# A change to a kernel

A Trainium2 kernel in raw Bass. Each change is traced through the code before it is run; then its result is given, and at the end why.

## The inputs

From the reference program:

~~~python
D_MODEL = 1024
BATCH = 1
SEQ = 2048
DEPTH = 1
DEC_BATCH = 8
DEC_SEQ = 8
PAST_LEN = 4096
PAGE_SIZE = 128
MIX_WIDTH = D_MODEL
ATT_HEADS = 8
ATT_KV_HEADS = 2
ATT_HEAD_DIM = 64
ATT_GROUP = ATT_HEADS // ATT_KV_HEADS
WINDOW = 128
ATT_BLOCK = WINDOW
ATT_SCALE = ATT_HEAD_DIM ** -0.5
ML_HEADS = 4
ML_V_DIM = 128
ML_QK_DIM = 64
ML_CHUNK = 64
ML_SCALE = ML_QK_DIM ** -0.5
D_FF = 2816
CONV_W = 3
EPS = 1e-6
ATT_Q_W = ATT_HEADS * ATT_HEAD_DIM
ATT_KV_W = ATT_KV_HEADS * ATT_HEAD_DIM
ML_QK_W = ML_HEADS * ML_QK_DIM
ML_V_W = ML_HEADS * ML_V_DIM
IN_WIDTH = ATT_Q_W + 2 * ATT_KV_W + 2 * ML_QK_W + 2 * ML_V_W + 2 * ML_HEADS
kernel_name = "hymba_swa_sink_mlstm_convffn_step"
_drawn_inputs = setup_inputs
def setup_inputs(seed: int = 0) -> dict:
    key = jax.random.key(seed)
    ks = jax.random.split(key, 24)
    f32 = jnp.float32
    nrm = lambda k, shape, s: jax.random.normal(k, shape, f32) * s
    b_gates = jnp.concatenate([
        nrm(ks[11], (DEPTH, ML_HEADS), 0.1),
        3.0 + nrm(ks[12], (DEPTH, ML_HEADS), 0.5)], axis=-1)
    return {
        "x_prompt": nrm(ks[0], (BATCH, SEQ, D_MODEL), 1.0),
        "x_sample": nrm(ks[1], (DEC_BATCH, DEC_SEQ, D_MODEL), 1.0),
        "cache_attn_k": nrm(ks[2], (DEPTH, DEC_BATCH, WINDOW, ATT_KV_HEADS, ATT_HEAD_DIM), 1.0),
        "cache_attn_v": nrm(ks[3], (DEPTH, DEC_BATCH, WINDOW, ATT_KV_HEADS, ATT_HEAD_DIM), 1.0),
        "state_mlstm_C": nrm(ks[4], (DEPTH, DEC_BATCH, ML_HEADS, ML_V_DIM, ML_QK_DIM), 0.1),
        "state_mlstm_n": nrm(ks[5], (DEPTH, DEC_BATCH, ML_HEADS, ML_QK_DIM), 0.1),
        "state_mlstm_m": nrm(ks[6], (DEPTH, DEC_BATCH, ML_HEADS), 1.0),
        "cache_ffn_conv": nrm(ks[7], (DEPTH, DEC_BATCH, CONV_W - 1, D_FF), 1.0),
        "norm_mix_w": 1.0 + nrm(ks[8], (DEPTH, D_MODEL), 0.02),
        "w_in": nrm(ks[9], (DEPTH, D_MODEL, IN_WIDTH), D_MODEL ** -0.5),
        "b_gates": b_gates,
        "q_norm_w": 1.0 + nrm(ks[13], (DEPTH, ATT_HEAD_DIM), 0.02),
        "k_norm_w": 1.0 + nrm(ks[14], (DEPTH, ATT_HEAD_DIM), 0.02),
        "sinks": nrm(ks[15], (DEPTH, ATT_HEADS), 0.5),
        "ml_norm_w": 1.0 + nrm(ks[16], (DEPTH, ML_V_W), 0.02),
        "w_out": nrm(ks[17], (DEPTH, MIX_WIDTH, D_MODEL), MIX_WIDTH ** -0.5),
        "norm_ffn_w": 1.0 + nrm(ks[18], (DEPTH, D_MODEL), 0.02),
        "w_ffn_in": nrm(ks[19], (DEPTH, D_MODEL, 2 * D_FF), D_MODEL ** -0.5),
        "conv_w": nrm(ks[20], (DEPTH, CONV_W, D_FF), CONV_W ** -0.5),
        "conv_b": nrm(ks[21], (DEPTH, D_FF), 0.02),
        "w_down": nrm(ks[22], (DEPTH, D_FF, D_MODEL), D_FF ** -0.5),
    }
def setup_inputs(seed=0):
    import zlib
    import numpy as np
    out = dict(_drawn_inputs(seed))
    spreads = {}
    factors = {'q_norm_w': 8.0,
     'k_norm_w': 2.9,
     'sinks': 64.0,
     'ml_norm_w': 6.984,
     'norm_ffn_w': 2.904,
     'conv_b': 5.636}
    for name, (base, spread) in spreads.items():
        noise = np.random.default_rng([zlib.crc32(name.encode()), seed]).standard_normal(out[name].shape)
        drawn = base * np.exp(spread * noise) if base else spread * noise
        out[name] = __import__('jax').numpy.asarray(drawn.astype(out[name].dtype))
    for name, factor in factors.items():
        out[name] = (out[name] * factor).astype(out[name].dtype)
    return out
~~~

## The kernel

This version passes the check below. Parts that the changes do not touch are left out, as marked.

~~~python
from contextlib import ExitStack
import concourse.bass as bass
from concourse import mybir
F32 = mybir.dt.float32
F32R = mybir.dt.float32r
ALU = mybir.AluOpType
ACT = mybir.ActivationFunctionType
AX = mybir.AxisListType.X
P = 128
D = 1024
KC = D // P
SEQ = 2048
NT = SEQ // P
SB, ST = 8, 8
NS = SB * ST
HQ, HKV, HD = 8, 2, 64
GQ = HQ // HKV
WIN = 128
MH, MQK, MV = 4, 64, 128
MVE = MV + 1
FF = 2816
# ... lines 22 to 27 left out
ATT_W = HQ * HD + 2 * HKV * HD
QW = HQ * HD
KVW = HKV * HD
# ... lines 31 to 52 left out
def wait(eng, sem, value):
    if isinstance(value, int) and value <= 0:
        return
    eng.wait_ge(sem, value)
class Steps:
    def __init__(self, sem, per=1):
        self.sem, self.per = sem, per
    def mark(self, ins):
        ins.then_inc(self.sem, 1)
    def wait(self, eng, tile, step=None):
        step = self.per - 1 if step is None else step
        wait(eng, self.sem, self.per * tile.n + step + 1)
# ... lines 65 to 67 left out
    def mark(self, dma, tile):
        dma.then_inc(self.sems[tile.p], 16)
    def wait(self, eng, tile):
        wait(eng, self.sems[tile.p], 16 * self.per * (tile.h + 1))
# ... lines 72 to 75 left out
class Stage:
# ... lines 77 to 80 left out
    def twin(self, name, shape):
        at = (self.nc.sbuf_base + 31) // 32 * 32
        raw = self.sb(f"{name}_raw", shape)
        return raw, self.nc.alloc_sbuf_tensor_at(f"{self.tag}_{name}_lo", shape, F32R, offset=at)
    def sem(self, name):
        self.sems.append(self.nc.alloc_semaphore(name=f"{self.tag}_{name}"))
        return self.sems[-1]
# ... lines 88 to 94 left out
class Weight:
    def __init__(self, keep, name, width, gates=0):
# ... lines 97 to 99 left out
        raw = keep.sb(f"{name}_raw", [P, KC * width])
        self.raw = raw[:, :].rearrange("p (c n) -> p c n", c=KC)
        self.lo_buf = keep.nc.alloc_sbuf_tensor_at(f"{keep.tag}_{name}_lo", [P, KC * width], F32R, offset=at)
        self.lo = self.lo_buf[:, :].rearrange("p (c n) -> p c n", c=KC)
        self.landed = [keep.sem(f"{name}_landed{n}") for n in range(KC // 2)]
        self.gates_landed = keep.sem(f"{name}_gates_landed")
    def load(self, sp, src):
        for c in range(KC):
            sp.dma_start(self.raw[:, c, 0:self.main], src[c * P:(c + 1) * P, :]).then_inc(self.landed[c // 2], 16)
    def load_gates(self, sp, src):
        sp.dma_start(self.raw[:, :, self.main:self.width], src.rearrange("(c p) n -> p c n", p=P)).then_inc(self.gates_landed, 16)
    def use(self, k, name):
        self.hi_buf = k.sb(f"{name}_hi", [P, KC * self.width], F32R)
        self.hi = self.hi_buf[:, :].rearrange("p (c n) -> p c n", c=KC)
        self.sems(k, name)
    def use_over(self, k, offset):
        self.hi_buf = k.nc.alloc_sbuf_tensor_at(f"{k.tag}_next_hi", [P, KC * self.width], F32R, offset=offset)
        self.hi = self.hi_buf[:, :].rearrange("p (c n) -> p c n", c=KC)
# ... lines 118 to 124 stand in the diff
            act.wait_ge(self.landed[c // 2], 32)
            at = slice(0, self.main)
            nc.scalar.activation(self.hi[:, c, at], self.raw[:, c, at], ACT.Copy).then_inc(self.rounded, 1)
    def subtract(self, nc, dve, chunks=range(KC)):
        for c in chunks:
            dve.wait_ge(self.rounded, c + 1)
# ... lines 131 to 141 stand in the diff
        nc.scalar.activation(self.hi[:, :, at], self.raw[:, :, at], ACT.Copy).then_inc(self.gates_rounded, 1)
    def subtract_gates(self, nc, dve):
        at = slice(self.main, self.width)
        dve.wait_ge(self.gates_rounded, 1)
# ... lines 146 to 152 stand in the diff
        self.proj = ahead.steps("ml_proj", ML_G)
        self.z_ready = ahead.steps("ml_z_ready", ML_G)
        self.os = ahead.sb("os", [P, 4, HD])
        self.os_out = ahead.sem("os_out")
        self.gz = ahead.sb("gz", [P, 2, NT + 1, MH])
# ... lines 158 to 168 left out
    def project_hi(self, nc, pe, bank, c):
        if c == 0:
            self.h_in.wait(pe, Tile(0, 0))
        pe.wait_ge(self.w.rounded, c + 1)
        at = slice(c * P, (c + 1) * P)
        for part in range(2):
            for g in range(ML_G):
                nc.tensor.matmul(bank[g][:, :], self.hh[:, 0, part, at], self.w.hi[:, c, g * ML_GW:(g + 1) * ML_GW],
# ... lines 177 to 186 stand in the diff
            if c == KC - 1:
                self.proj.mark(ins_)
    def keep_z(self, nc, act, bank, g):
        t = Tile(0, 0)
        self.proj.wait(act, t, g)
        self.z_ready.mark(nc.scalar.activation(self.z[:, 0, g * ML_GW:(g + 1) * ML_GW], bank[g][:, :], ACT.Copy))
def store_os(sp, o_dram, start):
    for kv in range(HKV):
# ... lines 195 to 201 left out
class Rooms:
    def __init__(self, nc, base):
        self.nc, self.base, self.end = nc, base, 0
    def room(self, size):
        self.end += size
        return self.end - size
# ... lines 208 to 211 left out
class OutStart:
    def __init__(self, nc, k, base):
# ... lines 214 to 222 left out
        chunks = lambda a: a[:, :].rearrange("p (c n) -> p c n", c=KC)
# ... lines 224 to 246 left out
    def load_x(self, sp, p, ins):
        src = ins["x_sample"].rearrange("b t d -> (b t) d") if p.sample else ins["x_prompt"][0, p.row:p.row + P, :]
# ... lines 249 to 253 left out
    def round_w(self, nc, act, chunks):
        for c in chunks:
            act.wait_ge(self.w_landed[c // 2], 32)
            nc.scalar.activation(self.w_hi[:, c, :], self.raw_of(c), ACT.Copy).then_inc(self.w_rounded, 1)
    def split_w(self, nc, dve, chunks):
        for c in chunks:
            dve.wait_ge(self.w_rounded, c + 1)
            nc.vector.tensor_tensor(self.w_lo[:, c, :], self.raw_of(c), self.w_hi[:, c, :].bitcast(F32), ALU.subtract).then_inc(self.w_ready, 1)
# ... lines 262 to 282 left out
class Constants:
    def __init__(self, nc, C, ins, k):
        self.nc, self.C, self.ins = nc, C, ins
# ... lines 286 to 289 left out
    def load(self, sp):
        nc, C, ins, landed = self.nc, self.C, self.ins, self.landed
        for dst, src in (
            (C["q_norm"], ins["q_norm_w"][0:1, :].partition_broadcast(P)),
            (C["k_norm"], ins["k_norm_w"][0:1, :].partition_broadcast(P)),
            (C["ml_norm"], ins["ml_norm_w"][0:1, :].partition_broadcast(P)),
            (C["gate_bias"], ins["b_gates"][0:1, :].partition_broadcast(P)),
        ):
            sp.dma_start(dst[:, :], src).then_inc(landed, 16)
# ... lines 299 to 301 left out
        with nc.allow_non_contiguous_dma(reason="a few gate biases and sinks"):
            sp.dma_start(C["sink_rows"][0:GQ, :], ins["sinks"][0, :].rearrange("(k j) -> j k", j=GQ)).then_inc(landed, 16)
# ... lines 304 to 312 left out
        nc, C = self.nc, self.C
# ... lines 314 to 319 left out
        nc, C = self.nc, self.C
# ... lines 321 to 340 left out
def attention(nc, block, k, C, bank, ins, outs, h_dram, o_dram, w, start, load_ahead):
    with ExitStack() as ctx:
        k.ctx = ctx
        const = Constants(nc, C, ins, k)
        next_w = start.w
# ... lines 346 to 364 left out
        qn = k.sb("qn", [P, QW])
# ... lines 366 to 379 left out
        ck = k.sb("ck", [P, SB, KVW])
        cv = k.sb("cv", [P, SB, KVW])
        ckT = k.sb("ckT", [P, SB, WIN + ST])
        vnew = k.sb("vnew", [ST, SB, KVW])
        qTs = k.sb("qTs", [P, SB, GQ * ST])
        mask_s = k.sb("mask_s", [P, WIN + ST])
        sink_s = k.sb("sink_s", [P, HKV])
# ... lines 387 to 391 left out
        kn_s = k.sb("kn_s", [NS, KVW])
# ... lines 393 to 402 left out
        z_ready = k.steps("z_ready", 2)
# ... lines 404 to 410 left out
        gates_kept = k.steps("gates_kept")
        qk_turned = k.steps("qk_turned", 2)
        q_kept = k.steps("q_kept")
        k_kept = k.steps("k_kept")
# ... lines 415 to 420 left out
        p_kept_v = k.steps("p_kept_v", 2)
# ... lines 422 to 428 left out
        samp = Tile(0, NT)
        gz = start.gz
        g_pe, g_dve, g_act, g_out = (k.sem(n) for n in ("g_pe", "g_dve", "g_act", "g_out"))
        GR = NT * MH
        row = lambda buf, n: buf[0:GR, n * P:(n + 1) * P]
        g_ig, g_fg, g_nab, g_ef, g_sp = (row(start.rows, n) for n in range(5))
# ... lines 435 to 440 left out
        s_in, sT_done, s_mask, s_keep, s_score, s_dve, s_act, s_turn, s_pv, s_os = (
            k.sem(n) for n in ("s_in", "s_turned", "s_mask", "s_keep", "s_score", "s_dve", "s_act", "s_turn", "s_pv", "s_os"))
# ... lines 443 to 450 left out
        def _(sp):
# ... lines 452 to 477 left out
            def load_caches():
                sp.dma_start(ck[:, :, :], ins["cache_attn_k"][0].rearrange("b s k d -> s b (k d)")).then_inc(s_in, 16)
                sp.dma_start(cv[:, :, :], ins["cache_attn_v"][0].rearrange("b s k d -> s b (k d)")).then_inc(s_in, 16)
                for b_ in range(SB):
                    for cache, out in ((ins["cache_attn_k"], outs["k_sample"]), (ins["cache_attn_v"], outs["v_sample"])):
                        sp.dma_start(out[0, b_, 0:WIN - ST].rearrange("s k d -> s (k d)"),
                                     cache[0, b_, ST:WIN].rearrange("s k d -> s (k d)")).then_inc(s_out, 16)
            def period(t):
                static = isinstance(t.i, int)
# ... lines 487 to 502 left out
            z_ready.wait(sp, samp)
            for b_ in range(SB):
                sp.dma_start(vnew[:, b_, :], z[b_ * ST:(b_ + 1) * ST, samp.p, QW + KVW:ATT_W]).then_inc(s_vnew, 16)
            store_o(Tile(0, NT - 2))
            sp.wait_ge(g_dve, 15)
            sp.dma_start(start.m_dram.rearrange("t (h p) -> (t h) p", h=MH), g_neg).then_inc(g_out, 16)
            sp.dma_start(outs["m_prompt"][0], g_starts[:, GR:GR + MH]).then_inc(g_out, 16)
# ... lines 510 to 513 left out
            for b_ in range(SB):
                sp.dma_start(outs["v_sample"][0, b_, WIN - ST:WIN].rearrange("s k d -> s (k d)"),
                             z[b_ * ST:(b_ + 1) * ST, samp.p, QW + KVW:ATT_W]).then_inc(s_out, 16)
            qk_normed.wait(sp, samp)
            for b_ in range(SB):
                sp.dma_start(outs["k_sample"][0, b_, WIN - ST:WIN].rearrange("s k d -> s (k d)"),
                             kn_s[b_ * ST:(b_ + 1) * ST, :]).then_inc(s_out, 16)
# ... lines 521 to 529 left out
        def _(pe):
            def turn_h(t):
# ... lines 532 to 535 left out
                q_kept.wait(pe, t - 2)
# ... lines 537 to 541 left out
            def project(t, g, chunks=range(KC)):
                r = rows(t)
                lo, hi = ((0, QW), (QW, w.width))[g]
                if g == 0:
                    h_split.wait(pe, t)
                if t.c == 1:
                    z_ready.wait(pe, t - 1, g)
                    if g == 1:
                        gates_kept.wait(pe, t - 1)
                if t.c == 0 and g == 1:
                    pe.wait_ge(w.gates_split, 1)
                for c in chunks:
                    if t.c == 0 and g == 0:
                        pe.wait_ge(w.split, c + 1)
# ... lines 556 to 574 left out
                    ins_ = nc.tensor.transpose(bank[2][:, j * P:j * P + r], qn[0:r, j * P:(j + 1) * P], C["ident"][0:r, 0:r])
                qk_turned.mark(ins_)
                qk_turned.mark(nc.tensor.transpose(bank[3][:, 0:r], kn[0:r, :], C["ident"][0:r, 0:r]))
            def values(t, first=False):
                p_kept_a.wait(pe, t)
                p_kept_v.wait(pe, t)
# ... lines 581 to 589 left out
            def scores(t, first=False):
                if t.c + 2 > NT:
                    q_kept.wait(pe, t)
                if first:
                    q_kept.wait(pe, t)
                    k_kept.wait(pe, t)
                parts = (1,) if first else (0, 1)
                for i in range(2):
                    for hh in range(2):
                        for pr in parts:
                            for kv in range(HKV):
# ... lines 601 to 607 left out
            turn_h(Tile(0, 0))
            project(Tile(0, 0), 0, range(4))
            turn_h(Tile(0, 1))
# ... lines 611 to 658 stand in the diff
                kv, bq = g // 2, g % 2
                part = slice(kv * HD, (kv + 1) * HD)
                for b4 in range(4):
                    ins_ = nc.tensor.matmul(bank[4 + kv][b4 * 32:(b4 + 1) * 32, bq * 256:bq * 256 + WIN + ST],
# ... lines 663 to 693 stand in the diff
            for g in range(4):
                kv, bq = g // 2, g % 2
                for b4 in range(4):
                    nc.tensor.matmul(bank[3][b4 * 32:(b4 + 1) * 32, g * HD:(g + 1) * HD], psT[:, g, b4 * 32:(b4 + 1) * 32],
                                     cv[:, bq * 4 + b4, kv * HD:(kv + 1) * HD], start=True, stop=False)
                for b4 in range(4):
# ... lines 700 to 705 stand in the diff
                r = rows(t)
                x_in.wait(act, t)
                x_var.wait(act, t - 2)
                x_square.wait(act, t - 1)
                x_square.mark(nc.scalar.activation(square[0:r, :], x[0:r, t.p, :], ACT.Square, accum_out=xss[0:r, t.p:t.p + 1]))
            def round_h(t):
# ... lines 712 to 714 left out
                for b in range(2):
                    h_turned.wait(act, t, b)
                    src = h_bank(t, b)[:, :].rearrange("p (c r) -> p c r", c=4)[:, :, 0:r]
                    dst = h_hi[:, t.p, b * 512:(b + 1) * 512].rearrange("p (c r) -> p c r", c=4)[:, :, 0:r]
                    h_rounded.mark(nc.scalar.activation(dst, src, ACT.Copy))
            def keep_z(t, g):
                r = rows(t)
                lo, hi = ((0, QW), (QW, ATT_W))[g]
                proj.wait(act, t, g)
                z_ready.mark(nc.scalar.activation(z[0:r, t.p, lo:hi], bank[g][0:r, 0:hi - lo], ACT.Copy))
            def keep_q(t):
                qk_turned.wait(act, t, 0)
                q_kept.mark(nc.scalar.activation(qT[:, :], bank[2][:, :], ACT.Copy))
            def exps(t):
                for h in range(HQ):
                    if h % 4 == 0:
                        s_stats.wait(act, t, h // 4)
                    ins_ = nc.scalar.activation(s[:, h * 256:(h + 1) * 256], s[:, h * 256:(h + 1) * 256], ACT.Exp,
                                                bias=neg_m[:, h:h + 1], scale=-1.0, accum_out=ssum[:, h:h + 1])
                    if h == 6:
                        s_stats.wait(act, t, 2)
                        nc.scalar.activation(esink[:, :], sink_m[:, :], ACT.Exp)
                    if h % 4 == 3:
                        s_exp.mark(ins_)
            def keep_p(t, first=False):
                for b in range(2):
                    p_turned.wait(act, t, b)
                    parts = slice(1, 2) if first else slice(0, 2)
# ... lines 743 to 748 stand in the diff
            round_h(Tile(0, 0))
            w.round(nc, act, range(2, 4))
            round_h(Tile(0, 1))
            w.round(nc, act, range(4, KC))
# ... lines 753 to 755 left out
            def period(t):
                static = isinstance(t.i, int)
                ahead = not (static and t.c + 2 > NT)
                if ahead:
                    square_x(t + 2)
                keep_z(t + 1, 0)
# ... lines 762 to 791 stand in the diff
            nc.scalar.activation(g_r[3], g_r[0], ACT.Exp, bias=g_neg[:, P - 1:P]).then_inc(g_act, 1)
            for g in range(ML_G):
                start.keep_z(nc, act, bank, g)
        @block.vector
        def _(dve):
# ... lines 797 to 805 left out
            def split_h(t):
                r = rows(t)
                for b in range(2):
                    h_rounded.wait(dve, t, b)
                    src = h_bank(t, b)[:, :].rearrange("p (c r) -> p c r", c=4)[:, :, 0:r]
                    hi = h_hi[:, t.p, b * 512:(b + 1) * 512].rearrange("p (c r) -> p c r", c=4)[:, :, 0:r]
                    dst = h_lo[:, t.p, b * 512:(b + 1) * 512].rearrange("p (c r) -> p c r", c=4)[:, :, 0:r]
                    h_split.mark(nc.vector.tensor_tensor(dst, src, hi.bitcast(F32), ALU.subtract))
            def keep_gates(t):
                r = rows(t)
                z_ready.wait(dve, t, 1)
                gates_kept.mark(nc.vector.tensor_tensor(gz[0:r, :, t.c, :], bank[1][0:r, ATT_W - QW:w.width - QW].rearrange("p (g h) -> p g h", g=2),
# ... lines 818 to 833 left out
            def keep_k(t):
                qk_turned.wait(dve, t, 1)
                k_kept.mark(nc.vector.tensor_copy(kT[:, t.p, :], bank[3][:, 0:P]))
            def keep_p(t, first=False):
                for b in range(2, 4):
# ... lines 839 to 841 left out
                    src = bank[4 + b][:, :].rearrange("p (h a r) -> p h a r", h=2, a=2)[:, :, parts, :]
                    p_kept_v.mark(nc.vector.tensor_copy(dst, src))
# ... lines 844 to 863 left out
                s_stats.mark(nc.vector.tensor_tensor(sink_m[:, :], C["sinks"][:, :], neg_m[:, :], ALU.add))
            def denominators(t):
                s_exp.wait(dve, t)
# ... lines 867 to 879 stand in the diff
                nc.vector.tensor_copy(g_fg, bank[2][0:GR, P:2 * P]).then_inc(g_dve, 1)
                dve.wait_ge(g_dve, 2)
                nc.vector.scalar_tensor_tensor(g_nab, g_fg, -1.0, g_fg, ALU.mult, ALU.min).then_inc(g_dve, 1)
            def local_scans():
                dve.wait_ge(g_act, 2)
                nc.vector.scalar_tensor_tensor(g_lf, g_fg, 0.0, g_sp, ALU.min, ALU.subtract).then_inc(g_dve, 1)
                dve.wait_ge(g_dve, 4)
                nc.vector.tensor_tensor_scan(g_b, C["ones"][0:GR, :], g_lf, 0.0, ALU.mult, ALU.add).then_inc(g_dve, 1)
                nc.vector.tensor_tensor_scan(g_local, g_lf, g_ig, NEG, ALU.add, ALU.max).then_inc(g_dve, 1)
            def tile_scans():
                dve.wait_ge(g_pe, 2)
                nc.vector.tensor_copy(g_ends, bank[4][0:1, 0:2 * GR]).then_inc(g_dve, 1)
                nc.vector.memset(g_starts, 0.0).then_inc(g_dve, 1)
                dve.wait_ge(g_dve, 8)
                by_head = lambda a_: a_.rearrange("o (t h) -> o h t", h=MH)
                for hd in range(MH):
                    nc.vector.tensor_tensor_scan(by_head(g_starts[:, MH:MH + GR])[:, hd], by_head(g_ends[:, 0:GR])[:, hd],
                                                 by_head(g_ends[:, GR:2 * GR])[:, hd], 0.0, ALU.add, ALU.max).then_inc(g_dve, 1)
            def stabilise():
                dve.wait_ge(g_pe, 3)
                nc.vector.tensor_copy(g_start, bank[4][0:GR, 2 * GR:2 * GR + 1]).then_inc(g_dve, 1)
                dve.wait_ge(g_dve, 13)
                nc.vector.scalar_tensor_tensor(g_m, g_b, g_start, g_local, ALU.add, ALU.max).then_inc(g_dve, 1)
                dve.wait_ge(g_dve, 14)
                nc.vector.tensor_tensor(g_neg, g_b, g_m, ALU.subtract).then_inc(g_dve, 1)
                nc.vector.tensor_tensor(g_r[0], g_ig, g_b, ALU.subtract).then_inc(g_dve, 1)
            def decays():
                dve.wait_ge(g_act, 3)
                nc.vector.tensor_scalar(g_diag, C["ident"][0:GR, 0:GR], g_r[1][:, P - 1:P], None, ALU.mult).then_inc(g_dve, 1)
            def keep_gate_cols():
                dve.wait_ge(g_pe, 4)
# ... lines 911 to 916 left out
            w.subtract(nc, dve, range(2))
            split_h(Tile(0, 0))
            norm_x(Tile(0, 1))
            w.subtract(nc, dve, range(2, 4))
            split_h(Tile(0, 1))
            w.subtract(nc, dve, range(4, KC))
# ... lines 923 to 931 left out
            def period(t):
                static = isinstance(t.i, int)
                ahead = not (static and t.c + 2 > NT)
                if ahead:
                    var_x(t + 2)
# ... lines 937 to 944 stand in the diff
                sum_z(t + 1)
                var_z(t + 1)
                if not (static and t.c == 0):
# ... lines 948 to 965 stand in the diff
                src = bank[4 + g // 2][:, (g % 2) * 256:(g % 2) * 256 + WIN + ST]
                ins_ = nc.vector.scalar_tensor_tensor(ss[:, g, :], src, ATT_SCALE, mask_s[:, :], ALU.mult, ALU.add)
            ins_.then_inc(s_dve, 1)
            dve.wait_ge(s_dve, 1)
            nc.vector.reduce_max(stat[:, 0, :], ss[:, :, :], axis=AX).then_inc(s_dve, 1)
            dve.wait_ge(s_dve, 2)
            sink_g = sink_s[:, :].unsqueeze(2).broadcast_to([P, HKV, 2])
            four = lambda a: a.rearrange("p (k b) -> p k b", k=HKV)
            nc.vector.tensor_tensor(four(stat[:, 1, :]), four(stat[:, 0, :]), sink_g, ALU.max).then_inc(s_dve, 1)
# ... lines 975 to 988 stand in the diff
            nc.vector.reciprocal(stat[:, 7, :], stat[:, 6, :]).then_inc(s_dve, 1)
# ... lines 990 to 995 stand in the diff
            nc.vector.tensor_tensor(os_[:, :, :], bank[3][:, 0:4 * HD].rearrange("p (g d) -> p g d", g=4),
                                    stat[:, 7, :].unsqueeze(2).broadcast_to([P, 4, HD]), ALU.mult).then_inc(s_os, 1)
        @block.gpsimd
        def _(pool):
# ... lines 1000 to 1006 left out
            def square_z(t):
                r = rows(t)
                z_ready.wait(pool, t, 1)
# ... lines 1010 to 1015 left out
            def weigh_qk(t):
                r = rows(t)
                z_scaled.wait(pool, t)
                qk_normed.mark(nc.gpsimd.tensor_tensor(
                    qn[0:r, :].rearrange("p (j k d) -> p k j d", k=HKV, d=HD),
                    qu[0:r, 0:QW].rearrange("p (k j d) -> p k j d", k=HKV, d=HD),
                    C["q_norm"][0:r, :].unsqueeze(1).unsqueeze(1).broadcast_to([r, HKV, GQ, HD]), ALU.mult))
                qk_normed.mark(nc.gpsimd.tensor_tensor(
                    key_rows(t)[0:r, :].rearrange("p (h d) -> p h d", d=HD), qu[0:r, QW:QW + KVW].rearrange("p (h d) -> p h d", d=HD),
                    C["k_norm"][0:r, :].unsqueeze(1).broadcast_to([r, HKV, HD]), ALU.mult))
# ... lines 1026 to 1034 left out
            def period(t):
                static = isinstance(t.i, int)
                if not (static and t.c + 2 > NT):
                    rstd_x(t + 2)
                square_z(t + 1)
                keep_v(t)
                rstd_z(t + 1)
                if static and t.c == NT - 1:
                    qk_turned.wait(pool, t)
# ... lines 1044 to 1050 stand in the diff
    slot = [(h % 2) * 2 + h // 2 for h in range(MH)]
    with ExitStack() as ctx:
        k.ctx = ctx
# ... lines 1054 to 1066 left out
        gz = start.gz
# ... lines 1068 to 1088 left out
        h_in, proj, z_ready = start.h_in, start.proj, start.z_ready
# ... lines 1090 to 1116 left out
        samp = Tile(0, ML_SAMPLE_AT)
        last = Tile(0, NT)
# ... lines 1119 to 1300 left out
        def _(pe):
# ... lines 1302 to 1321 left out
                    ins_ = nc.tensor.transpose(qk_bank(t)[:, n * P:n * P + r], z[0:r, t.p, QM + n * P:QM + (n + 1) * P], C["ident"][0:r, 0:r])
# ... lines 1323 to 1348 left out
            def turn_gates():
                inter_kept.wait(pe, samp - 1)
                for n in range(2):
                    ins_ = nc.tensor.transpose(bank[4][0:MH, n * NS:(n + 1) * NS], gz[0:NS, n, NT, :], C["ident"][0:NS, 0:NS])
                sig(ins_, "gates_turned")
            def turn_states(q):
                for n in range(4):
                    b_, j = (4 * q + n) // 2, (4 * q + n) % 2
# ... lines 1357 to 1361 left out
                    ins_ = nc.tensor.transpose(bank[7][:, j * SB:(j + 1) * SB], n0[:, j * P:(j + 1) * P], C["ident"][0:SB, 0:SB])
# ... lines 1363 to 1378 left out
                    nc.tensor.transpose(bank[7][0:NS, n * MH:(n + 1) * MH], R[:, n, :], C["ident"][0:MH, 0:MH])
# ... lines 1380 to 1382 left out
                sig(nc.tensor.transpose(bank[7][0:SB, 16 + MH * SB:16 + MH * SB + MH], sc, C["ident"][0:MH, 0:MH]), "spread")
# ... lines 1384 to 1408 left out
                    ins_ = nc.tensor.transpose(bank[5][0:NS, hd * P:(hd + 1) * P], iT[:, hd, :], C["ident"][:, :])
# ... lines 1410 to 1421 left out
                    ins_ = nc.tensor.transpose(bank[4][:, j * P:(j + 1) * P], CT[:, j, 0:MV], C["ident"][:, :])
# ... lines 1423 to 1477 left out
        def _(act):
# ... lines 1479 to 1486 left out
            def keep_qk(t):
                r = rows(t)
                turned.wait(act, t)
                src = qk_bank(t)[:, :].rearrange("p (n r) -> p n r", r=P)
# ... lines 1491 to 1811 left out
        self.last, self.before = Tile(0, NT), Tile(0, NT - 1)
# ... lines 1813 to 1842 left out
        self.index, self.base, self.pn, self.sample = index, base, prompt, samples > 0
# ... lines 1844 to 1859 left out
KH = KC // 2
# ... lines 1861 to 1867 left out
def late(nc, block, k, first, bank, ident, mhalf, ins, outs, o_dram, x1_dram, h2_dram, conv_cols, halo, ml_end):
    CC = SB * (CW - 1) + CW + 1
# ... lines 1870 to 1952 left out
    FIRST, LAST = (groups[0], 0), (groups[-1], NP - 1)
# ... lines 1954 to 1986 left out
    def b_piece(u, q):
        raw, lo, hi = b_raw[u], b_lo[u], b_hi[u]
# ... lines 1989 to 2010 left out
    def kept_parts(p, b):
# ... lines 2012 to 2015 left out
        for half in range(2):
            lo, hi = max(at_, half * G.H), min(end_, (half + 1) * G.H)
# ... lines 2018 to 2022 left out
    def _(sp):
# ... lines 2024 to 2053 left out
        def load_b(u, i):
            src = ins["w_ffn_in"][0].rearrange("(c p) n -> p c n", p=P)[:, :, i * 2 * P + u * FF:i * 2 * P + u * FF + 2 * P]
# ... lines 2056 to 2069 left out
        def load_next_a(G):
            last = (groups[G.index - 1], NP - 1)
            free = (6, 9, 10, 12, 13, 13, 13) if G.index == 1 else range(7, 14)
            for slot in A_ORDER:
                w_prod(sp, last, free[slot])
                if slot in (A11, A12, A22):
                    part, col = slot != A11, G.base + G.H * (slot == A22)
                    src = h2_dram[:, 0, part * KH:(part + 1) * KH, col:col + G.H]
                else:
                    src = s_slots(G, (S1, S2, S3, S4).index(slot))
# ... lines 2080 to 2132 left out
        for G in groups:
# ... lines 2134 to 2144 left out
            H = groups[G.index + 1]
# ... lines 2146 to 2172 left out
    def _(pe):
# ... lines 2174 to 2203 left out
        def unit(r, u):
            G, i = r
            free = (before(r), 5 + 3, 5 + 4, 3) if u == 0 else (r, 3, 4, 1)
            for n, (a, b, bk) in enumerate(PRODUCTS):
# ... lines 2208 to 2227 left out
                hi, lo = A_hi(a, G), A_lo(a, G)
# ... lines 2229 to 2291 left out
    def _(act):
# ... lines 2293 to 2322 left out
        def round_b(r, u, q):
# ... lines 2324 to 2329 left out
            raw, _, hi = b_piece(u, q)
            nc.scalar.activation(hi, raw, ACT.Copy).then_inc(b_rounded, 1)
        def round_d(r, x):
            w_din(act, r, 15)
            raw, hi, _ = d_parts(r)
# ... lines 2335 to 2342 left out
        def round_act_last(q, x):
            lo, hi = pieces(LAST)[q]
# ... lines 2345 to 2357 left out
        def conv_head(r, x):
# ... lines 2359 to 2363 left out
            nc.scalar.activation(t[:, x, 0:G.TG], whole(G, x), ACT.Identity, scale=cc[:, x, CC - 2:CC - 1],
                                 bias=cc[:, x, CC - 1:CC]).then_inc(t_made, 1)
# ... lines 2366 to 2452 left out
    def _(dve):
# ... lines 2454 to 2477 left out
        def split_b(r, u, q):
# ... lines 2479 to 2482 left out
            raw, lo, hi = b_piece(u, q)
            nc.vector.tensor_tensor(lo, raw, hi.bitcast(F32), ALU.subtract).then_inc(b_split, 1)
        def split_d(r, x):
            w_drnd(dve, r, x)
            raw, hi, lo = d_parts(r)
            nc.vector.tensor_tensor(lo[:, d_half(x)], raw[:, d_half(x)], hi[:, d_half(x)].bitcast(F32), ALU.subtract).then_inc(d_split, 1)
        def split_act(r, x, q=0):
            lo, hi = pieces(r)[q]
            w_arnd(dve, r, 2 * q + x)
            nc.vector.tensor_tensor(act_lo[:, x, lo:hi], t[:, x, lo:hi], act_hi[:, x, lo:hi].bitcast(F32), ALU.subtract).then_inc(act_split, 1)
        def combine(r, u, s):
# ... lines 2494 to 2506 left out
            src = hi_half(G, 0) if s in (0, 1, 3) else dst
# ... lines 2508 to 2582 left out
        def turn_over(G):
            H = groups[G.index + 1]
# ... lines 2585 to 2758 left out
def trunk_step(nc, ins, outs, h_dram, o_dram, x1_dram, h2_dram):
    rows = SB * (CW - 1)
    with ExitStack() as outer:
        def kept(name, shape):
            return outer.enter_context(nc.sbuf_tensor(name, shape, F32))
        ident = kept("ident", [P, P])
        mhalf = kept("mhalf", [P, HQ + HKV])
        bank = [outer.enter_context(nc.psum_tensor(f"bank{b}", [P, 512], F32)) for b in range(8)]
# ... lines 2767 to 2774 left out
        C = constant_buffers(nc, inner)
# ... lines 2776 to 2804 left out
def kernel(**inputs):
# ... lines 2806 to 2820 left out
    h2_dram = nc.dram_tensor("h2_parts", (P, 2, KC, SEQ + NS), F32, kind="Internal").ap()
# ... lines 2822 to 2824 left out
~~~

## The check

Each version is built for the chip and then run in the instruction-level simulator with its race detector on. The run must end, and the outputs must be finite and agree with the reference within bounds. A version can fail by a data race, a semaphore race, a deadlock, NaN or inf, wrong values, a read of memory that it has not written, or a refusal by the build. The simulator fills memory that was never written with NaN and refuses most reads of bytes that still belong to an earlier tile.

## Change 1, to the kernel above

~~~diff
--- before.py
+++ after.py
@@ -118,7 +118,7 @@
         self.hi_offset = offset
         self.sems(k, "next")
     def sems(self, k, name):
-        self.rounded, self.split, self.split_pool = k.sem(f"{name}_rounded"), k.sem(f"{name}_split"), k.sem(f"{name}_split_pool")
+        self.rounded, self.split = k.sem(f"{name}_rounded"), k.sem(f"{name}_split")
         self.gates_rounded, self.gates_split = k.sem(f"{name}_gates_rounded"), k.sem(f"{name}_gates_split")
     def round(self, nc, act, chunks=range(KC)):
         for c in chunks:
@@ -131,11 +131,6 @@
             at = slice(0, self.main)
             nc.vector.tensor_tensor(self.lo[:, c, at], self.raw[:, c, at], self.hi[:, c, at].bitcast(F32),
                                     ALU.subtract).then_inc(self.split, 1)
-    def subtract_pool(self, nc, pool, chunks):
-        for c in chunks:
-            pool.wait_ge(self.rounded, c + 1)
-            nc.gpsimd.tensor_tensor(self.lo[:, c, :], self.raw[:, c, :], self.hi[:, c, :].bitcast(F32),
-                                    ALU.subtract).then_inc(self.split_pool, 1)
     def round_gates(self, nc, act):
         at = slice(self.main, self.width)
         act.wait_ge(self.gates_landed, 16)
@@ -146,7 +141,6 @@
         nc.vector.tensor_tensor(self.lo[:, :, at], self.raw[:, :, at], self.hi[:, :, at].bitcast(F32),
                                 ALU.subtract).then_inc(self.gates_split, 1)
 class MlstmStart:
-    POOL_CHUNKS, DVE_CHUNKS = (1, 4), (0, 2, 3, 5, 6, 7)
     def __init__(self, ahead, m_dram):
         self.w = Weight(ahead, "ml_w", ML_W)
         self.h_in = ahead.landed("ml_h_in")
@@ -177,10 +171,7 @@
                                  start=c == 0 and part == 0, stop=False)
     def project_lo(self, nc, pe, bank, c):
         at = slice(c * P, (c + 1) * P)
-        if c in self.POOL_CHUNKS:
-            pe.wait_ge(self.w.split_pool, self.POOL_CHUNKS.index(c) + 1)
-        else:
-            pe.wait_ge(self.w.split, self.DVE_CHUNKS.index(c) + 1)
+        pe.wait_ge(self.w.split, c + 1)
         for g in range(ML_G):
             ins_ = nc.tensor.matmul(bank[g][:, :], self.hh[:, 0, 0, at], self.w.lo[:, c, g * ML_GW:(g + 1) * ML_GW],
                                     start=False, stop=c == KC - 1)
@@ -611,48 +602,61 @@
             project(Tile(0, 0), 0, range(4, KC))
             project(Tile(0, 0), 1)
             pe.wait_ge(const.built, const.ALL)
+            def turn_gates():
+                for n in range(2):
+                    ins_ = nc.tensor.transpose(bank[2][0:GR, n * P:(n + 1) * P], gz[:, n, 0:NT, :].rearrange("p t h -> p (t h)"), C["ident"][:, :])
+                ins_.then_inc(g_pe, 1)
+            def spread_masks(t):
+                q_kept.wait(pe, t)
+                nc.tensor.matmul(bank[2][:, 256:256 + WIN + ST], C["sel_t"][:, :], C["mask_s8"][:, :], start=True, stop=True)
+                nc.tensor.matmul(bank[2][:, 448:448 + HKV], C["sel_j"][:, :], C["sink_rows"][:, :], start=True, stop=True).then_inc(s_mask, 1)
+            def turn_cache(b):
+                for c in range(4):
+                    ins_ = nc.tensor.transpose(bank[2][:, c * P:(c + 1) * P], ck[:, b * 4 + c, :], C["ident"][:, :])
+                ins_.then_inc(sT_done, 1)
             def period(t):
                 static = isinstance(t.i, int)
+                end = t.c == NT - 1
                 project(t + 1, 0)
                 turn_qk(t)
                 if not (static and t.c == 0):
                     turn_p(t - 1, first=static and t.c == 1, banks=range(2))
+                if end:
+                    spread_masks(t)
+                    turn_gates()
                 project(t + 1, 1, range(4))
                 if not (static and t.c == 0):
                     turn_p(t - 1, first=static and t.c == 1, banks=range(2, 4))
+                if end:
+                    pe.wait_ge(s_in, 32)
+                    pe.wait_ge(g_dve, 2)
+                    pe.wait_ge(s_keep, 2)
+                    turn_cache(0)
                 project(t + 1, 1, range(4, KC))
                 if not (static and t.c + 2 > NT):
                     turn_h(t + 2)
                 if not (static and t.c == 0):
                     values(t - 1, first=static and t.c == 1)
+                if end:
+                    pe.wait_ge(s_keep, 3)
+                    turn_cache(1)
                 scores(t, first=static and t.c == 0)
             tiles_each(period, 0, NT)
             last = Tile(0, NT - 1)
-            for n in range(2):
-                ins_ = nc.tensor.transpose(bank[2][0:GR, n * P:(n + 1) * P], gz[:, n, 0:NT, :].rearrange("p t h -> p (t h)"), C["ident"][:, :])
-            ins_.then_inc(g_pe, 1)
-            pe.wait_ge(s_in, 32)
-            for b in range(2):
-                z_ready.wait(pe, samp, b)
-                if b == 1:
-                    gates_kept.wait(pe, samp)
-                for c in range(4):
-                    ins_ = nc.tensor.transpose(bank[b][:, c * P:(c + 1) * P], ck[:, b * 4 + c, :], C["ident"][:, :])
-                ins_.then_inc(sT_done, 1)
+            z_ready.wait(pe, samp)
+            gates_kept.wait(pe, samp)
+            pe.wait_ge(s_act, 1)
+            for c in range(3):
+                start.project_hi(nc, pe, bank, c)
             qk_normed.wait(pe, samp)
-            pe.wait_ge(g_dve, 2)
             o_ready.wait(pe, last - 1)
             for j in range(GQ):
-                ins_ = nc.tensor.transpose(bank[2][:, j * P:j * P + NS], qn[0:NS, j * P:(j + 1) * P], C["ident"][0:NS, 0:NS])
+                ins_ = nc.tensor.transpose(bank[3][:, j * NS:(j + 1) * NS], qn[0:NS, j * P:(j + 1) * P], C["ident"][0:NS, 0:NS])
             qk_turned.mark(ins_)
-            qk_turned.mark(nc.tensor.transpose(bank[3][:, 0:NS], kn_s[:, :], C["ident"][0:NS, 0:NS]))
+            qk_turned.mark(nc.tensor.transpose(bank[3][:, GQ * NS:(GQ + 1) * NS], kn_s[:, :], C["ident"][0:NS, 0:NS]))
             turn_p(last, banks=range(2))
             turn_p(last, banks=range(2, 4))
-            p_kept_v.wait(pe, last)
-            nc.tensor.matmul(bank[7][:, 0:WIN + ST], C["sel_t"][:, :], C["mask_s8"][:, :], start=True, stop=True)
-            nc.tensor.matmul(bank[7][:, 256:256 + HKV], C["sel_j"][:, :], C["sink_rows"][:, :], start=True, stop=True).then_inc(s_mask, 1)
-            pe.wait_ge(s_keep, 5)
-            pe.wait_ge(s_act, 1)
+            pe.wait_ge(s_keep, 7)
             k_kept.wait(pe, samp)
             p_kept_a.wait(pe, last)
             for g in range(4):
@@ -663,31 +667,33 @@
                                             qTs[part, bq * 4 + b4, :], ckT[part, bq * 4 + b4, :], start=True, stop=True)
             ins_.then_inc(s_score, 1)
             values(last)
-            for c in range(5):
-                start.project_hi(nc, pe, bank, c)
+            start.project_hi(nc, pe, bank, 3)
             pe.wait_ge(g_dve, 6)
+            pe.wait_ge(s_dve, 1)
             for n, src in enumerate((g_b, g_local)):
                 ins_ = nc.tensor.transpose(bank[4][0:1, n * GR:(n + 1) * GR], src[:, P - 1:P], C["ident"][0:GR, 0:GR])
             ins_.then_inc(g_pe, 1)
-            for c in range(5, KC):
+            for c in range(4, 7):
                 start.project_hi(nc, pe, bank, c)
             pe.wait_ge(g_dve, 12)
             nc.tensor.transpose(bank[4][0:GR, 2 * GR:2 * GR + 1], g_starts[:, 0:GR], C["ident"][0:1, 0:1]).then_inc(g_pe, 1)
-            for c in (0, 2, 1, 3):
+            start.project_hi(nc, pe, bank, 7)
+            for c in range(3):
                 start.project_lo(nc, pe, bank, c)
             pe.wait_ge(s_act, 6)
-            pe.wait_ge(s_keep, 7)
+            p_kept_v.wait(pe, last)
             for g in range(4):
                 nc.tensor.transpose(bank[6][:, g * P:(g + 1) * P], ss[:, g, 0:WIN], C["ident"][:, :])
                 ins_ = nc.tensor.transpose(bank[7][0:ST, g * P:(g + 1) * P], ss[:, g, WIN:WIN + ST], C["ident"][:, :])
             ins_.then_inc(s_turn, 1)
-            for c in (5, 4, 6, 7):
+            for c in range(3, 6):
                 start.project_lo(nc, pe, bank, c)
             pe.wait_ge(g_act, 5)
             pe.wait_ge(g_dve, 17)
             for n in range(4):
                 nc.tensor.transpose(bank[5][:, n * GR:(n + 1) * GR], g_r[n], C["ident"][0:GR, 0:GR])
             nc.tensor.matmul(bank[5][:, 4 * GR:5 * GR], C["ones"][0:GR, :], g_diag, start=True, stop=True).then_inc(g_pe, 1)
+            start.project_lo(nc, pe, bank, 6)
             pe.wait_ge(s_dve, 9)
             pe.wait_ge(s_vnew, 16 * SB)
             o_ready.wait(pe, last)
@@ -700,6 +706,7 @@
                     ins_ = nc.tensor.matmul(bank[3][b4 * 32:(b4 + 1) * 32, g * HD:(g + 1) * HD], psnT[:, g, b4 * 32:(b4 + 1) * 32],
                                             vnew[:, bq * 4 + b4, kv * HD:(kv + 1) * HD], start=False, stop=True)
             ins_.then_inc(s_pv, 1)
+            start.project_lo(nc, pe, bank, 7)
         @block.scalar
         def _(act):
             def square_x(t):
@@ -743,6 +750,11 @@
                     dst = pT[:, b * 512:(b + 1) * 512].rearrange("p (h a r) -> p h a r", h=2, a=2)[:, :, parts, :]
                     src = bank[4 + b][:, :].rearrange("p (h a r) -> p h a r", h=2, a=2)[:, :, parts, :]
                     p_kept_a.mark(nc.scalar.activation(dst, src, ACT.Copy))
+            def soft_gates():
+                act.wait_ge(g_dve, 3)
+                nc.scalar.activation(g_ef, g_nab, ACT.Exp).then_inc(g_act, 1)
+                act.wait_ge(g_act, 1)
+                nc.scalar.activation(g_sp, g_ef, ACT.Ln, bias=1.0).then_inc(g_act, 1)
             square_x(Tile(0, 0))
             square_x(Tile(0, 1))
             w.round(nc, act, range(2))
@@ -762,30 +774,27 @@
                 keep_q(t)
                 if not (static and t.c == 0):
                     keep_p(t - 1, first=static and t.c == 1)
+                if t.c == NT - 1:
+                    soft_gates()
                 keep_z(t + 1, 1)
                 if ahead:
                     round_h(t + 2)
                 else:
-                    next_w.round(nc, act, range(3))
+                    next_w.round(nc, act, range(2))
+                    act.wait_ge(sT_done, 2)
+                    nc.scalar.activation(ckT[:, 4:8, 0:WIN], bank[2][:, :].rearrange("p (b s) -> p b s", b=4), ACT.Copy).then_inc(s_act, 1)
+                    next_w.round(nc, act, range(2, 3))
                 exps(t)
             tiles_each(period, 0, NT)
             last = Tile(0, NT - 1)
-            qk_turned.wait(act, samp, 0)
-            src = bank[2][:, :].rearrange("p (j r) -> p j r", j=GQ)[:, :, 0:NS].rearrange("p j (b t) -> p b j t", t=ST)
-            for b_ in range(SB):
-                ins_ = nc.scalar.activation(qTs[:, b_, :].rearrange("p (j t) -> p j t", j=GQ), src[:, b_], ACT.Copy)
-            ins_.then_inc(s_act, 1)
             keep_p(last)
-            act.wait_ge(g_dve, 3)
-            nc.scalar.activation(g_ef, g_nab, ACT.Exp).then_inc(g_act, 1)
-            act.wait_ge(g_act, 1)
-            nc.scalar.activation(g_sp, g_ef, ACT.Ln, bias=1.0).then_inc(g_act, 1)
-            next_w.round(nc, act, range(3, KC))
+            next_w.round(nc, act, range(3, 6))
             act.wait_ge(s_dve, 5)
             for g in range(4):
                 nc.scalar.activation(ss[:, g, :], ss[:, g, :], ACT.Exp, bias=stat[:, 2, g:g + 1],
                                      accum_out=stat[:, 4, g:g + 1]).then_inc(s_act, 1)
             nc.scalar.activation(stat[:, 5, :], stat[:, 3, :], ACT.Exp).then_inc(s_act, 1)
+            next_w.round(nc, act, range(6, KC))
             act.wait_ge(g_dve, 16)
             nc.scalar.activation(g_r[1], g_neg, ACT.Exp, bias=g_start).then_inc(g_act, 1)
             nc.scalar.activation(g_r[2], g_m, ACT.Exp, scale=-1.0).then_inc(g_act, 1)
@@ -867,13 +876,24 @@
                 s_den.mark(nc.vector.tensor_tensor(den[:, :], ssum[:, :], esink[:, :], ALU.add))
                 s_den.wait(dve, t, 0)
                 s_den.mark(nc.vector.reciprocal(rden[:, :], den[:, :]))
+            def keep_masks():
+                dve.wait_ge(s_mask, 1)
+                nc.vector.tensor_copy(mask_s[:, :], bank[2][:, 256:256 + WIN + ST]).then_inc(s_keep, 1)
+                nc.vector.tensor_copy(sink_s[:, :], bank[2][:, 448:448 + HKV]).then_inc(s_keep, 1)
             def keep_cache():
+                dve.wait_ge(sT_done, 1)
+                nc.vector.tensor_copy(ckT[:, 0:4, 0:WIN], bank[2][:, :].rearrange("p (b s) -> p b s", b=4)).then_inc(s_keep, 1)
+            def clear_stats():
                 nc.vector.memset(stat[:, 0, :], 0.0).then_inc(s_keep, 1)
                 nc.vector.memset(stat[:, 1, :], 0.0).then_inc(s_keep, 1)
                 nc.vector.memset(stat[:, 6, :], 0.0).then_inc(s_keep, 1)
-                for b in range(2):
-                    dve.wait_ge(sT_done, b + 1)
-                    nc.vector.tensor_copy(ckT[:, b * 4:(b + 1) * 4, 0:WIN], bank[b][:, :].rearrange("p (b s) -> p b s", b=4)).then_inc(s_keep, 1)
+            def keep_qk_s():
+                qk_turned.wait(dve, samp, 1)
+                k_kept.mark(nc.vector.tensor_copy(ckT[:, :, WIN:WIN + ST], bank[3][:, GQ * NS:(GQ + 1) * NS].rearrange("p (b t) -> p b t", t=ST)))
+                src = bank[3][:, 0:GQ * NS].rearrange("p (j b t) -> p b j t", j=GQ, t=ST)
+                for b_ in range(SB):
+                    ins_ = nc.vector.tensor_copy(qTs[:, b_, :].rearrange("p (j t) -> p j t", j=GQ), src[:, b_])
+                ins_.then_inc(s_keep, 1)
             def local_gates():
                 dve.wait_ge(g_pe, 1)
                 nc.vector.tensor_copy(g_ig, bank[2][0:GR, 0:P]).then_inc(g_dve, 1)
@@ -937,8 +957,13 @@
                 if ahead:
                     norm_x(t + 2)
                 keep_k(t)
+                if t.c == NT - 1:
+                    local_gates()
+                    keep_masks()
                 if not (static and t.c == 0):
                     keep_p(t - 1, first=static and t.c == 1)
+                if t.c == NT - 1:
+                    keep_cache()
                 keep_gates(t + 1)
                 if ahead:
                     split_h(t + 2)
@@ -948,18 +973,14 @@
                     denominators(t - 1)
                     keep_o(t - 1)
                 softmax_stats(t, first=static and t.c == 0)
-                if static and t.c == NT - 1:
-                    local_gates()
-                    keep_cache()
             tiles_each(period, 0, NT)
             last = Tile(0, NT - 1)
-            qk_turned.wait(dve, samp, 1)
-            k_kept.mark(nc.vector.tensor_copy(ckT[:, :, WIN:WIN + ST], bank[3][:, 0:NS].rearrange("p (b t) -> p b t", t=ST)))
+            clear_stats()
+            keep_qk_s()
+            local_scans()
+            next_w.subtract(nc, dve, range(1))
             denominators(last)
             keep_p(last)
-            dve.wait_ge(s_mask, 1)
-            nc.vector.tensor_copy(mask_s[:, :], bank[7][:, 0:WIN + ST]).then_inc(s_keep, 1)
-            nc.vector.tensor_copy(sink_s[:, :], bank[7][:, 256:256 + HKV]).then_inc(s_keep, 1)
             dve.wait_ge(s_score, 1)
             dve.wait_ge(s_keep, 7)
             for g in range(4):
@@ -975,14 +996,12 @@
             dve.wait_ge(s_dve, 3)
             nc.vector.tensor_scalar(stat[:, 2, :], stat[:, 1, :], -1.0, None, ALU.mult).then_inc(s_dve, 1)
             nc.vector.tensor_tensor(four(stat[:, 3, :]), sink_g, four(stat[:, 1, :]), ALU.subtract).then_inc(s_dve, 1)
-            local_scans()
             keep_o(last)
-            next_w.subtract(nc, dve, (0, 2))
+            next_w.subtract(nc, dve, range(1, 2))
             tile_scans()
-            next_w.subtract(nc, dve, (3,))
+            next_w.subtract(nc, dve, range(2, 3))
             stabilise()
-            next_w.subtract(nc, dve, (5, 6, 7))
-            decays()
+            next_w.subtract(nc, dve, range(3, 4))
             dve.wait_ge(s_act, 6)
             nc.vector.tensor_tensor(stat[:, 6, :], stat[:, 4, :], stat[:, 5, :], ALU.add).then_inc(s_dve, 1)
             dve.wait_ge(s_dve, 6)
@@ -990,6 +1009,9 @@
             dve.wait_ge(s_turn, 1)
             nc.vector.tensor_copy(psT[:, :, :], bank[6][:, :].rearrange("p (g r) -> p g r", g=4)).then_inc(s_dve, 1)
             nc.vector.tensor_copy(psnT[:, :, :], bank[7][0:ST, :].rearrange("p (g r) -> p g r", g=4)).then_inc(s_dve, 1)
+            next_w.subtract(nc, dve, range(4, 5))
+            decays()
+            next_w.subtract(nc, dve, range(5, KC))
             keep_gate_cols()
             dve.wait_ge(s_pv, 1)
             dve.wait_ge(s_dve, 9)
@@ -1044,7 +1066,6 @@
                     pool.dma_start(outs["k_prompt"][0, 0].rearrange("s k d -> s (k d)"), kn[:, :]).then_inc(k_out, 16)
                 weigh_qk(t + 1)
             tiles_each(period, 0, NT)
-            next_w.subtract_pool(nc, pool, start.POOL_CHUNKS)
 def mlstm(nc, block, k, C, bank, ins, outs, h_dram, o_dram, start, first):
     QM, KM, VM, OM = 0, MLQ, 2 * MLQ, 2 * MLQ + MLV
     G, GW = ML_G, ML_GW
~~~

### Trace

1. The diff, hunk by hunk.
- `sems`, `subtract_pool`, `POOL_CHUNKS`: the Pool's share of the weight split is removed, and `split` counts all chunks.
- `project_lo`: waits `split >= c + 1`.
- PE: `turn_gates`, `spread_masks` and `turn_cache` move into period 15, all on bank 2. Sample q/k transposes go to bank 3. The `project_hi` and `project_lo` calls are redistributed.
- ACT: `soft_gates` moves into period 15. ACT copies the second cache half (`s_act` 1). The sample q copy leaves ACT. Rounding is regrouped.
- DVE: `keep_masks`, `keep_cache`, `clear_stats` and `keep_qk_s` are new or altered. `local_gates` and `local_scans` come earlier, `decays` later, and subtraction goes in order 0 to 7.
- Pool: the tail call is removed.

2. Does the `end` test fire only once? The old DVE test had `static and`; the new ones are plain `t.c == NT - 1`. `scores` already evaluates `if t.c + 2 > NT`, and `project` evaluates `if t.c == 1`, on every tile, so `t.c` is usable in a Python test. `tiles_each` is not printed. A loop body whose constant part reached 15 would be needed for a second hit, and nothing printed suggests one.

3. Bank 2 in period 15, on PE.
- `turn_qk(15)` fills it. `spread_masks` waits `q_kept` of tile 15, ACT's read of the whole bank.
- Masks take columns 256 to 391 (136 wide) and sinks 448 to 449. Gates take 0 to 255 on 64 partitions. Nothing overlaps.
- Each matmul is complete in itself (`start=True, stop=True`). The PSUM page says `first_mm` clears bits and not data, so the masks survive.

4. Can DVE read bank 2 while PE writes it?
- `local_gates` waits `g_pe` 1, set by the last gate transpose. Matmuls complete in order, so the masks are finished too.
- `keep_masks` then waits `s_mask` 1 and raises `s_keep` to 2.
- PE waits `s_in` 32, `g_dve` 2 and `s_keep` 2 before `turn_cache(0)`. Both gate copies and both mask copies are done.
- DVE waits `sT_done` 1, copies, and `s_keep` becomes 3. PE waits 3 before `turn_cache(1)`. ACT waits `sT_done` 2 and raises `s_act` to 1.
- PE waits `s_act` 1 before `project_hi` can touch bank 2. That wait closes the chain.

5. Is `gz` complete for tile 15 when transposed? `keep_gates(15)` runs in DVE period 14, ahead of `split_h(16)`. PE's `project(16, 0)` waits `h_split` of tile 16, and DVE is a strict FIFO. Tile 16's gates go to index `NT`, outside `0:NT`. The transposes come after that wait.

6. Cycle test within period 15.
- ACT does `keep_z(16,0)`, `keep_q(15)`, `keep_p(14)`, then waits `g_dve` 3. DVE supplies it after `keep_k(15)`, from `g_pe` 1. PE supplies that after `q_kept(15)`, which ACT marked earlier.
- DVE's `keep_p(14)` follows `keep_masks` and needs `turn_p` for banks 6 and 7. PE issues those before it waits for `s_keep` 2.
- DVE's `keep_cache` needs `sT_done` 1, which PE issues before `project(16,1,4..7)`. `keep_gates(16)` comes after `keep_cache`.
- ACT's wait for `sT_done` 2 follows `keep_z(16,1)` and `keep_p(14)`, so `values(14)` has its inputs. No cycle appears.
- `s_in` 32 depends on where SP calls `load_caches`, which is left out. The printed `z_ready.wait(sp, samp)` comes later in SP's order, but the call is not visible.

7. Does `project_hi` collide with other banks?
- `ML_G` is not printed. Both versions write `bank[3]` with `start=True` for PV while the ML sums are open. Width 512 + 1024 = 1536 fits three banks, 0 to 2.
- Before `project_hi(0)`, PE waits `z_ready` (its default is the last step), `gates_kept(samp)` and `s_act` 1. Banks 0, 1 and 2 are released.
- Nothing afterwards writes these three banks. Gates, masks and caches are finished; sample q/k use bank 3. No second `start` clears their bits.

8. Does `h_in` arrive for the earlier `project_hi(0)`? Its load is left out. In the old order `project_hi(0)` preceded the transposes giving `g_pe` 2, hence `g_dve` 15, so the load could not sit behind SP's `g_dve` 15 wait. The printed waits before that one, `z_ready(samp)` and the store of tile 14, need nothing after the new `project_hi`.

9. Bank 3.
- q takes four 64-column blocks, columns 0 to 255, and k takes 256 to 319. `keep_qk_s` reads `(j b t)` with 4, 8, 8 and k with 8, 8. Shapes agree; `src[:, b_]` is `[P, 4, 8]`, as is its destination.
- PE waits `o_ready(last - 1)` first. DVE read tile 15's k before `keep_o(14)`.
- `values(last)` may write bank 3 and follows `s_keep` 7 and `k_kept(samp)`, so DVE's reads are over. PV waits `o_ready(last)`.

10. Counts.
- `s_keep`: masks 2, cache 3, memsets 6, q copy 7. PE and DVE both wait 7.
- `s_act`: 1, four exps to 5, the sink exp 6. Waits for 6 fit. PE waits 1 before the scores read ACT's `ckT[:, 4:8]`.
- `g_dve`: 3 local, 6 scans, 7 and 8, 12 heads, 13, 14, 15, 16, then 17 for `decays`. `g_act`: 2, 3, 5. All match.
- `s_dve` keeps its order: 1, 2, 3, 5, 6, 7, 9.

11. Banks 4 to 7 at the tail.
- Sample scores wait `p_kept_a(last)` for banks 4 and 5.
- The `g_b` transposes into bank 4 formerly sat behind `g_dve` 6, which implied the score reads. `local_scans` now runs before them, so that implication is gone. The new `pe.wait_ge(s_dve, 1)` replaces it, and that increment follows all four reads.
- Banks 6 and 7 wait `p_kept_v(last)`. The mask use of bank 7 is gone.

12. Tail deadlock test.
- `project_hi(6)` needs `rounded` 7, after ACT's exps, which need `s_dve` 5. DVE gets there from `s_score`, already issued.
- DVE has splits 0 to 3 done before waiting `s_turn`. PE needs split 3 before giving it.
- `project_lo(5)` needs split 6, behind `decays` (`g_act` 3). ACT gives that after `g_dve` 16, which DVE raised before `s_turn`.
- `keep_gate_cols` needs `g_pe` 4. PE then needs only `g_act` 5 and `g_dve` 17. `s_pv` comes after. No cycle.

13. Pool removal. `subtract` covers `0:self.main` where Pool covered the full width. `MlstmStart` passes no gates, so the two should be equal; the line setting `main` is left out. Chunks 0 to 7 are each split once, in order, so `split >= c + 1` names chunk c. No printed line still uses `split_pool`.

14. Early writes. The gate rows in `start.rows` are now written in the middle of period 15. Whether they lie over something live is in left-out lines. `ckT`, `qTs` and `mask_s` have their own `k.sb` buffers. The rounding of next chunks still starts after `keep_z(16,1)`.

15. Weighing. No printed line yields a fault. The riskiest new access is bank 2, passed among PE, ACT and DVE in period 15. It is closed by `pe.wait_ge(s_keep, 2)`, `pe.wait_ge(s_keep, 3)` and `pe.wait_ge(s_act, 1)`. Bank 4 is closed by `pe.wait_ge(s_dve, 1)`. What remains open is the unseen placement of `load_caches` and `start.rows`. The forecast is a pass.

Verdict before the run: it passes the check (chance of passing: 82 in 100).

### Result

The version passed the check. It also gave the right result on a Trainium2 chip.

## Why change 1 passed

A near version failed with a data race:

~~~text
PsumBankConflict: PSUM bank conflict (core 0): DVE READ(bank2) and the earlier PE WRITE(bank2) both use PSUM bank 2, partitions 0-31, and nothing orders them: the earlier instruction is PE instruction #1900 and engine DVE is only synchronized with PE instructions through #1898.
Prior Instruction I-2317 :  PE Matmult out=[dt.float32@bank2_set+448:[[512, 128], [1, 2]]] in=[dt.float32@sink_rows_set:[[2, 4], [1, 2]], dt.float32@sel_j_set:[[128, 4], [1, 128]]] start_tensor_calc=True stop_tensor_calc=True tile_size=(32, 128) tile_position=(0, 0)  update:S[att_s_mask]++1
[cut]
~~~

From that version to this one:

~~~diff
--- before.py
+++ after.py
@@ -603,10 +603,10 @@
             project(Tile(0, 0), 1)
             pe.wait_ge(const.built, const.ALL)
-            def turn_gates(t):
-                q_kept.wait(pe, t)
+            def turn_gates():
                 for n in range(2):
                     ins_ = nc.tensor.transpose(bank[2][0:GR, n * P:(n + 1) * P], gz[:, n, 0:NT, :].rearrange("p t h -> p (t h)"), C["ident"][:, :])
                 ins_.then_inc(g_pe, 1)
-            def spread_masks():
+            def spread_masks(t):
+                q_kept.wait(pe, t)
                 nc.tensor.matmul(bank[2][:, 256:256 + WIN + ST], C["sel_t"][:, :], C["mask_s8"][:, :], start=True, stop=True)
                 nc.tensor.matmul(bank[2][:, 448:448 + HKV], C["sel_j"][:, :], C["sink_rows"][:, :], start=True, stop=True).then_inc(s_mask, 1)
@@ -623,6 +623,6 @@
                     turn_p(t - 1, first=static and t.c == 1, banks=range(2))
                 if end:
-                    turn_gates(t)
-                    spread_masks()
+                    spread_masks(t)
+                    turn_gates()
                 project(t + 1, 1, range(4))
                 if not (static and t.c == 0):
~~~

The easiest break is bank 2 in period 15, where gate transposes and mask matmuls share one bank and DVE reads it. The PSUM page has two engines on one bank and quadrant collide even at disjoint columns, so, with no PE wait for DVE between the gate and mask writes, DVE's first read must follow the last of them, not only the write of its own columns.

DVE's first reader, `local_gates`, waits only `g_pe` 1. Here `spread_masks(t)` is issued before `turn_gates()`, which raises `g_pe` on its last transpose. The TensorE page has matmuls complete in program order, so `g_pe` 1 covers the masks too. `pe.wait_ge(g_dve, 2)` and `pe.wait_ge(s_keep, 2)` then hold `turn_cache(0)` until all four copies are done.

The near version issued the gates first. Its message has DVE synchronized through PE #1898, while #1900, the sink matmul at `bank2_set+448` updating `att_s_mask`, is still unordered. #1898 is likely the last gate transpose, and the read likely a gate copy in `local_gates`. The diff swaps the calls and moves `q_kept.wait(pe, t)` into whichever runs first.

The kernel before the change wrote the masks to bank 7, so in that phase bank 2 held only the gates.

The trace in hindsight. The forecast was right. Step 4 decided it: `g_pe` 1 comes from the last gate transpose, and in-order completion covers the masks issued before it. That is exactly the order the near version lacked. Step 3 alone, "Nothing overlaps", would not have sufficed, since disjoint columns still collide. One clause of step 7 is false: it says both versions write `bank[3]` for PV "while the ML sums are open". In the old order every `project_lo`, chunk 7 with its `stop` included, came before PV; only the new order leaves `project_lo` of chunk 7 after it. The step's conclusion for the new version, that nothing later writes banks 0 to 2, is unaffected. The recounts hold: mask columns 256 to 391, `s_keep` 2, 3, 6, 7, `s_act` 1, 5, 6, `g_dve` 17, `g_act` 5, `s_dve` 9. Steps 2, 6, 7, 8, 13 and 14 leaned on left-out lines: `tiles_each`, the `load_caches` call, the value of `ML_G`, the `h_in` load, the line setting `main`, and the placement of `start.rows`. The passing run settles those doubts for this version.

To carry over. When work for several readers is packed into one PSUM bank, check that the first reader on another engine is ordered after the last PE write to that bank and quadrant, not merely after the write of its own columns, or that PE's later writes there wait for that reader.
